# Two-layer trunk: delta-rule, HGRN and SSD mixers, cross-attention, FFNs, final norm

A Trainium2 kernel in Tile, and a series of changes to it. Each change is traced through the code, then its result is given.

The residual stream for 256 tokens stays in the four SBUF tiles `h`, and weights arrive by DMA in 4 KiB-per-partition `wr` tiles that ScalarE and VectorE split into a high and a low float32r part. `xstat` multiplies them on TensorE, three matmuls per k step and token half, into the four `acc` PSUM slots and appends the last of the three to the list `stream`. The inputs of `xstat` are held as high and low operand pairs in the 16 slots of tag `u`, while scratch lives in the tagged slots of pool `m` and in the three `mx` PSUM banks. Data and slot dependencies are tracked by the scheduler from the tile accesses. `behind` adds a NoSync edge on top of them, which places an instruction after a chosen matmul.

## The inputs

The reference program's inputs, by name, type and shape:

~~~text
x: float32 [1, 256, 2048]
mem: float32 [1, 256, 2048]
norm_mix: float32 [2, 2048]
norm_xattn: float32 [2, 2048]
norm_mem: float32 [2, 2048]
norm_ffn: float32 [2, 2048]
norm_final: float32 [2048]
hy_w_in: float32 [1, 2048, 8208]
hgrn_lb_logits: float32 [2, 1024]
hgrn_norm: float32 [1, 1024]
gdn_conv_w: float32 [1, 4, 3072]
gdn_a_log: float32 [1, 8]
gdn_dt_bias: float32 [1, 8]
gdn_norm: float32 [1, 1024]
hy_w_out: float32 [1, 2048, 2048]
ssd_w_in: float32 [1, 2048, 10304]
ssd_conv_w: float32 [1, 4, 6144]
ssd_conv_b: float32 [1, 6144]
ssd_dt_bias: float32 [1, 64]
ssd_a_log: float32 [1, 64]
ssd_d: float32 [1, 64]
ssd_norm: float32 [1, 4096]
ssd_w_out: float32 [1, 4096, 2048]
xa_wq: float32 [2, 2048, 512]
xa_wk: float32 [2, 2048, 512]
xa_wv: float32 [2, 2048, 512]
xa_wo: float32 [2, 512, 2048]
ffn_w_gate: float32 [2, 2048, 5632]
ffn_w_up: float32 [2, 2048, 5632]
ffn_w_down: float32 [2, 5632, 2048]
~~~

## The kernel

This version passes the check below.

~~~python
from contextlib import ExitStack
import numpy as np
import concourse.bass as bass
import concourse.tile as tile
from concourse import mybir
from concourse._compat import with_exitstack
F32 = mybir.dt.float32
F32R = mybir.dt.float32r
U32 = mybir.dt.uint32
I32 = mybir.dt.int32
AF = mybir.ActivationFunctionType
ALU = mybir.AluOpType
AX = mybir.AxisListType
PSUM = bass.MemoryType.PSUM
P = 128
D = 2048
T = 256
KT = D // P
DFF = 5632
EPS = 1e-6
COLS = {}
_n = 0
for _name, _w in (("norm_mix", 32), ("norm_xattn", 32), ("norm_mem", 32), ("norm_ffn", 32), ("norm_final", 16),
                  ("lb", 16), ("hgrn_norm", 8), ("gdn_conv", 96), ("gdn_norm", 8),
                  ("ssd_conv", 192), ("ssd_conv_b", 48), ("ssd_norm", 32), ("ssd_d", 32),
                  ("gdn_a_log", 8), ("gdn_dt_bias", 8), ("ssd_a_log", 64), ("ssd_dt_bias", 64)):
    COLS[_name] = (_n, _w)
    _n += _w
NCOLS = _n
C_ID, C_GT, C_LE = 0, 128, 256
C_SUM, C_REST, C_HALF = 384, 512, 640
C_LV = 768
LEVELS = (1, 2, 4, 8, 16, 32, 64)
BLOCKS = {
    "hy_w_in": [(0, KT, n, 512) for n in range(0, 8192, 512)] + [(0, KT, 8144, 64)],
    "hy_w_out": [(k, nk, n, 512) for k, nk in ((8, 4), (12, 4), (0, 4), (4, 4)) for n in range(0, D, 512)],
    "ssd_w_in": ([(0, KT, n, 512) for n in range(0, 8192, 512)] + [(0, KT, n, 512) for n in range(8192, 10240, 512)]
                 + [(0, KT, 10240, 64)]),
    "ssd_w_out": [(k, KT, n, 512) for k in (0, KT) for n in range(0, D, 512)],
    "xa_wq": [(0, KT, 0, 512)], "xa_wk": [(0, KT, 0, 512)],
    "xa_wv": [(0, KT, 0, 512)],
    "xa_wo": [(0, 4, n, 512) for n in range(0, D, 512)],
    "ffn_w_gate": [(0, KT, n, 512) for n in range(0, DFF, 512)],
    "ffn_w_up": [(0, KT, n, 512) for n in range(0, DFF, 512)],
    "ffn_w_down": ([(k, nk, n, 512) for k, nk in ((0, 16), (16, 16), (32, 12)) for n in range(0, 1536, 512)]
                   + [(0, 16, 1536, 512), (16, 16, 1536, 512)]
                   + [(32, 12, n, 256) for n in (1536, 1792)]),
}
FIRST = {}
for _name, _blocks in BLOCKS.items():
    _t = 0
    for _k, _nk, _c, _w in _blocks:
        FIRST[_name, _k, _c, _w] = _t
        _t += _nk * _w // 1024
BUFS = {"b2": 4, "tmp": 2, "sm": 2}
NCST = C_LV + 128 * len(LEVELS)
def constants():
    a = np.arange(P)[:, None]
    b = np.arange(P)[None, :]
    same = a // 64 == b // 64
    parts = [a == b, a > b, a <= b, (a <= b) & same, (a > b) & same, (a < 64) & (b >= 0)]
    for s in LEVELS:
        parts.append(((b // s) % 2 == 1) & (a // s == b // s - 1))
    return np.concatenate([p.astype(np.float32) for p in parts], axis=1)
@with_exitstack
def trunk(ctx: ExitStack, tc: tile.TileContext, A: dict, out: bass.AP):
    nc = tc.nc
    pe, act, dve, pool = nc.tensor, nc.scalar, nc.vector, nc.gpsimd
    cp = ctx.enter_context(tc.tile_pool(name="const", bufs=1))
    wp = ctx.enter_context(tc.tile_pool(name="w", bufs=4))
    up = ctx.enter_context(tc.tile_pool(name="u", bufs=16))
    mp = ctx.enter_context(tc.tile_pool(name="m", bufs=1))
    dp = ctx.enter_context(tc.tile_pool(name="d", bufs=1, space=bass.MemoryType.DRAM))
    pa = ctx.enter_context(tc.tile_pool(name="pa", bufs=4, space=PSUM))
    pt = ctx.enter_context(tc.tile_pool(name="pt", bufs=1, space=PSUM))
    pm = ctx.enter_context(tc.tile_pool(name="pm", bufs=3, space=PSUM))
    cols = cp.tile([P, NCOLS], F32, name="cols")
    nc.scalar.dma_start(cols[:, 0:KT], A["cols"][:, 0:KT])
    warm = cp.tile([P, 1], F32, name="warm")
    pool.memset(warm, 1.0)
    act.activation(warm, warm, AF.Square)
    cst = cp.tile([P, C_LV], F32, name="cst")
    ident = cst[:, C_ID:C_ID + P]
    le = cst[:, C_LE:C_LE + P]
    eps = cp.tile([P, 1], F32, name="eps")
    pool.memset(eps, EPS)
    gt, csum, rest, half = (cst[:, c:c + P] for c in (C_GT, C_SUM, C_REST, C_HALF))
    ones = cp.tile([P, 1], F32, name="ones")
    pool.memset(ones, 1.0)
    def later(ins):
        return tc.keep_in_program_order(ins)
    def constants_in():
        later(nc.sync.dma_start(cst[:, 0:C_SUM], A["cst"][:, 0:C_SUM]))
        nc.gpsimd.dma_start(cst[:, C_SUM:], A["cst"][:, C_SUM:C_LV])
        later(nc.sync.dma_start(cols[:, KT:], A["cols"][:, KT:]))
    def col(name, i=0, n=1):
        o = COLS[name][0] + i
        return cols[:, o:o + n]
    def mm(o, lhsT, rhs, start=True, stop=True):
        return pe.matmul(o, lhsT=lhsT, rhs=rhs, start=start, stop=stop, skip_group_check=True)
    def tt(e, o, a, b, op):
        e.tensor_tensor(o, a, b, op=op)
    def stt(o, a, s, b, op0, op1):
        dve.scalar_tensor_tensor(o, a, s, b, op0=op0, op1=op1)
    def t4(tag, shape, dt=F32):
        return mp.tile(shape, dt, name=tag, tag=tag, bufs=BUFS.get(tag, 1))
    def psb(shape=None):
        return pm.tile(shape or [P, 512], F32, name="mx", tag="mx")
    def log_exp_tables():
        tc.keep_in_program_order(act.preload_act_table_set("natural_log_exp_and_others"))
    def rsqrt(o, x, n, eps=EPS):
        shape = list(o.shape)
        tag = "b2" if shape[-1] > 8 else "sm"
        v, w = t4(tag, shape), t4(tag, shape)
        if isinstance(eps, float):
            dve.tensor_scalar(v, x, 1.0 / n, eps, op0=ALU.mult, op1=ALU.add)
        else:
            stt(v, x, 1.0 / n, eps, ALU.mult, ALU.add)
        dve.tensor_scalar(o.bitcast(I32), v.bitcast(I32), -0.5, float(0x5F3759DF), op0=ALU.mult, op1=ALU.add)
        for _ in range(3):
            tt(dve, w, o, o, ALU.mult)
            stt(w, w, -0.5, v, ALU.mult, ALU.mult)
            stt(o, w, 1.5, o, ALU.add, ALU.mult)
    def split(hi, lo, src):
        act.copy(hi, src)
        tt(dve, lo, src, hi.bitcast(F32), ALU.subtract)
    def wtiles(W, k0, nk, n0, n):
        step = 1024 // n
        name, layer = W
        t = FIRST[name, k0, n0, n]
        for kg in range(0, nk, step):
            raw = wp.tile([P, step, n], F32, name="wr", tag="wr", bufs=4)
            nc.sync.dma_start(raw, A[name][layer, t + kg // step].rearrange("p (k n) -> p k n", n=n))
            wh = wp.tile([P, step, n], F32R, name="wh", tag="wh")
            wl = wp.tile([P, step, n], F32R, name="wl", tag="wl")
            split(wh, wl, raw)
            for kk in range(step):
                yield kg + kk, wh[:, kk, :], wl[:, kk, :]
    def wstat(W, n0, u):
        acc = pa.tile([P, T], F32, name="acc", tag="acc")
        raw = wp.tile([P, KT, 64], F32, name="wr", tag="wr", bufs=4)
        nc.sync.dma_start(raw, A[W[0]][W[1], FIRST[W[0], 0, n0, 64]].rearrange("p (k n) -> p k n", n=64))
        for k in range(KT):
            if k % 8 == 0:
                w = wp.tile([P, 8, 2, 64], F32R, name="wh", tag="wh")
                split(w[:, :, 0], w[:, :, 1], raw[:, k:k + 8])
            for i, x in enumerate(u[k // 4]):
                mm(acc, w[:, k % 8].rearrange("p a n -> p (a n)"), x[:, k % 4, :], k == 0 and i == 0,
                   k == KT - 1 and i == 1)
        return acc
    stream, waiting = [], []
    def later_in_stream(ins, n):
        waiting.append((len(stream) + n - 1, ins))
    def xstat(W, n0, n, u, *rows):
        accs = [pa.tile([P, n], F32, name="acc", tag="acc") for _ in range(2)]
        rows = rows or ((0, KT),)
        nk = sum(r[1] for r in rows)
        tiles = (t[1:] for r in rows for t in wtiles(W, *r, n0, n))
        for k, (wh, wl) in enumerate(tiles):
            for a in range(2):
                xh = u[k // 4][0][:, k % 4, a * P:(a + 1) * P]
                xl = u[k // 4][1][:, k % 4, a * P:(a + 1) * P]
                mm(accs[a], xh, wh, k == 0, False)
                mm(accs[a], xh, wl, False, False)
                stream.append(mm(accs[a], xl, wh, False, k == nk - 1))
                for at, ins in waiting:
                    if at == len(stream) - 1:
                        behind(ins, stream[-1])
        return accs
    def utiles():
        return (up.tile([P, 4, T], F32R, name="u", tag="u"), up.tile([P, 4, T], F32R, name="u", tag="u"))
    class Lazy(list):
        def __init__(self, make):
            super().__init__()
            self.make = make
        def __getitem__(self, i):
            while len(self) <= i:
                self.make(len(self))
            return super().__getitem__(i)
    class SquareSum:
        def __init__(self):
            self.s = cp.tile([P, T], F32, name="ss", tag="ss", bufs=2)
            self.first = True
        def add(self, src):
            for i in range(2):
                q = t4("b2", [P, 2, T])
                act.activation(q, src[:, 2 * i:2 * i + 2], AF.Square)
                if self.first:
                    tt(dve, self.s, q[:, 0], q[:, 1], ALU.add)
                    self.first = False
                else:
                    tt(dve, q[:, 0], q[:, 0], q[:, 1], ALU.add)
                    tt(dve, self.s, self.s, q[:, 0], ALU.add)
        def column(self, n):
            r = cp.tile([P, 2], F32, name="r", tag="r", bufs=2)
            ps = psb([P, 2])
            for a in range(2):
                mm(ps[:, a:a + 1], self.s[:, a * P:(a + 1) * P], ones)
            rsqrt(r, ps, n)
            return r
    class Norm:
        def __init__(self, gain, load, r):
            self.gain = gain
            self.load = load
            self.u = Lazy(self.block)
            self.r = r
        def block(self, nb):
            src = self.load(nb)
            hi, lo = utiles()
            for c in range(4):
                g = col(self.gain[0], self.gain[1] + nb * 4 + c)
                act.activation(hi[:, c], src[:, c], AF.Copy, scale=g)
                stt(lo[:, c], src[:, c], g, hi[:, c].bitcast(F32), ALU.mult, ALU.subtract)
            self.u.append((hi, lo))
        def column(self):
            if callable(self.r):
                self.r = self.r()
            return self.r
    h = [cp.tile([P, 2, 512], F32, name=f"h{nb}") for nb in range(4)]
    def turned(src, i, ps=None, late=0):
        if ps is None:
            ps = psb([P, 2, T])
        for x in range(2):
            c = 2 * i + x
            for a in range(2):
                ins = pe.transpose(ps[:, x, a * P:(a + 1) * P], src[a][:, c * P:(c + 1) * P], ident)
                if late:
                    later_in_stream(ins, late)
        return ps
    class RowNorm:
        def __init__(self, gain):
            self.gain = gain
            self.u = []
            self.ss = cp.tile([P, 2, 4], F32, name="rss", tag="rss", bufs=2)
            self.r = None
        def block(self, nb, src, late=0):
            op = utiles()
            hi, lo = op
            for i in range(2):
                ps = turned((src[:, 0], src[:, 1]), i, None, late)
                for x in range(2):
                    c = 2 * i + x
                    g = col(self.gain[0], self.gain[1] + nb * 4 + c)
                    act.activation(hi[:, c], ps[:, x], AF.Copy, scale=g)
                    stt(lo[:, c], ps[:, x], g, hi[:, c].bitcast(F32), ALU.mult, ALU.subtract)
            self.u.append(op)
            self.squares(nb, src)
        def squares(self, nb, src):
            for a in range(2):
                act.activation(t4("b2", [P, 512]), src[:, a], AF.Square, accum_out=self.ss[:, a, nb:nb + 1])
        def column(self):
            if self.r is None:
                self.r = cp.tile([P, 2], F32, name="r", tag="r", bufs=2)
                s = t4("sm", [P, 2])
                dve.tensor_reduce(s, self.ss, axis=AX.X, op=ALU.add)
                rsqrt(self.r, s, D)
            return self.r
    def blk(W, nb):
        return W[nb * 512:(nb + 1) * 512, :].rearrange("(k p) t -> p k t", p=P)
    def behind(ins, other):
        tc.add_manual_dep(getattr(ins, "ins", ins), getattr(other, "ins", other).name, mybir.DependencyInfo(
            mybir.DependencyClass.NoSync, mybir.DependencyReason.DATA), reason="order")
    def project(W, u, rows, done=None, parts=None):
        for nb in range(4):
            n = 256 if nb == 3 and (W[0], rows[0][0], nb * 512, 512) not in FIRST else 512
            for c in range(0, 512, n):
                for a, acc in enumerate(xstat(W, nb * 512 + c, n, u, *rows)):
                    hb = h[nb][:, a, c:c + n]
                    tt(dve, hb, hb, acc, ALU.add)
                    if parts:
                        parts(nb, a, c, n)
            if done:
                done(nb)
    def softplus(o, x, shape):
        e = t4("b2", shape)
        w = t4("b2", shape)
        c = t4("b2", shape)
        act.activation(e, x, AF.Abs)
        act.activation(e, e, AF.Exp, scale=-1.0)
        dve.tensor_scalar(w, e, 1.0, None, op0=ALU.add)
        dve.tensor_scalar(c, w, -1.0, None, op0=ALU.add)
        tt(dve, c, e, c, ALU.subtract)
        act.activation(w, w, AF.Ln)
        act.activation(e, w, AF.Exp, scale=-1.0)
        tt(dve, c, c, e, ALU.mult)
        tt(dve, c, c, w, ALU.add)
        stt(o, x, 0.0, c, ALU.max, ALU.add)
    def conv(c, x, w):
        act.activation(c, x, AF.Copy, scale=w[:, 3:4])
        for s in range(1, 4):
            stt(c[:, s:T], x[:, 0:T - s], w[:, 3 - s:4 - s], c[:, s:T], ALU.mult, ALU.add)
    def evict(o, accs, r, func):
        with tc.high_priority():
            for a in range(2):
                act.activation(o[a], accs[a], func, scale=r[:, a:a + 1])
                if func == AF.Sigmoid:
                    stt(o[a], accs[a], r[:, a:a + 1], o[a], ALU.mult, ALU.mult)
    def rows(N, W, n0, func=AF.Copy, first=None):
        accs = xstat(W, n0, 512, N.u)
        if first:
            first()
        r = N.column()
        o = t4("raw", [P, 2, 512])
        o = [o[:, 0], o[:, 1]]
        evict(o, accs, r, func)
        return o
    def columns(N, W, n0, func=AF.Copy, first=None, late=0):
        o = rows(N, W, n0, func, first)
        for i in range(2):
            yield i, turned(o, i, pt.tile([P, 2, T], F32, name="tn", tag="tn"), late)
    def heads_by_token(N, W, n0, c0):
        s = t4("w", [P, T])
        act.copy(s, wstat(W, n0, N.u))
        ps = psb([P, 2, P])
        for a in range(2):
            pe.transpose(ps[:, a], s[:, a * P:(a + 1) * P], ident)
        o = t4("b2", [P, 2, 64 - c0])
        act.copy(o, ps[:, :, 64 + c0:P])
        tt(dve, o, o, ps[:, :, c0:64], ALU.add)
        return o
    def decays(gs, h0, pool_e):
        gs, gr = gs
        R, E = t4("tmp", [P, 4, 2, P]), t4(pool_e, [P, 4, 3, P])
        nc.gpsimd.dma_start(R, gr[h0:h0 + 4].partition_broadcast(P))
        s = gs[:, :, h0:h0 + 4].rearrange("p c m -> p m c")
        by64 = lambda x, c: x.rearrange("p m a (c i) -> p m (a c) i", i=64) if c == 4 else \
            x.rearrange("p m (c i) -> p m c i", i=64)
        tt(dve, by64(E[:, :, 0:2], 4), by64(R, 4), s[:, :, 0:4].unsqueeze(3).to_broadcast([P, 4, 4, 64]), ALU.add)
        tt(dve, by64(E[:, :, 2], 2), by64(R[:, :, 1], 2), s[:, :, 4:6].unsqueeze(3).to_broadcast([P, 4, 2, 64]), ALU.add)
        dve.tensor_scalar(E[:, :, ::2], E[:, :, ::2], 0.0, None, op0=ALU.min)
        act.activation(E, E, AF.Exp)
        return E
    def decay_parts(gT, n):
        gr, gd = t4("b2", [n, 2, P]), dp.tile([n, 2, P], F32, name=f"rows{n}")
        ps = psb([n, 2, P])
        for a in range(2):
            mm(ps[:, a], gT[:, a], csum)
        act.copy(gr, ps)
        nc.gpsimd.dma_start(gd, gr)
        gs = t4("gs", [P, 6, n])
        ps = psb([P, 6, n])
        mm(ps[:, 0:2], csum, gT)
        mm(ps[:, 2:4], rest, gT)
        mm(ps[:, 4], gt, gT[:, 0])
        mm(ps[:, 5], gt, gT[:, 0], True, False)
        mm(ps[:, 5], half, gT[:, 1], False, True)
        act.activation(gs[:, 0::4], ps[:, 0:2], AF.Copy, scale=-1.0)
        act.activation(gs[64:P, 1::4], ps[64:P, 0:2], AF.Copy, scale=-1.0)
        act.copy(gs[0:64, 1::4], ps[0:64, 2:4])
        act.copy(gs[:, 2:4], ps[:, 4:6])
        return gs, gd
    turns = []
    def head_norm(o_ps, gate, yT, eps):
        ms = cp.tile([P, 2, 4], F32, name="hms", tag="hms", bufs=1)
        for a in range(2):
            sq = t4("b2", [P, 4, P])
            act.activation(sq, o_ps[a], AF.Square)
            dve.tensor_reduce(ms[:, a], sq, axis=AX.X, op=ALU.add)
        rsqrt(ms, ms, P, eps)
        for a in range(2):
            y = t4("b2", [P, 4, P])
            for m in range(4):
                stt(y[:, m], o_ps[a][:, m], ms[:, a, m:m + 1], gate[:, a, m * P:(m + 1) * P], ALU.mult, ALU.mult)
            for m in range(4):
                ins = pe.transpose(yT[m // 2][:, m % 2, a * P:(a + 1) * P], y[:, m], ident)
                if (a, m) == (0, 0):
                    turns.append(ins)
    def head_out(yT, norm, g, home=None):
        hi, lo = home or utiles()
        for m in range(4):
            w = col(norm, g * 4 + m)
            ps = yT[m // 2][:, m % 2, :]
            act.activation(hi[:, m, :], ps, AF.Copy, scale=w)
            stt(lo[:, m, :], ps, w, hi[:, m, :].bitcast(F32), ALU.mult, ALU.subtract)
        return hi, lo
    def operand_home():
        o = up.tile([P, 2, 512], F32, name="uf", tag="u")
        pool.memset(o[:, 0, 0:1], 0.0)
        return o
    def gate_rows(N, W, n0, func=AF.Silu, tag="gate", n=512):
        o = t4(tag, [P, 2, 512]) if isinstance(tag, str) else tag
        for c in range(0, 512, n):
            accs = xstat(W, n0 + c, n, N.u)
            evict([o[:, a, c:c + n] for a in range(2)], accs, N.column(), func)
        return o
    def hybrid(N, nxt):
        W = ("hy_w_in", 0)
        lv = t4("big", [P, len(LEVELS) + 1, P])
        mask64 = lv[:, len(LEVELS), :].rearrange("p (a b) -> p a b", a=2)
        pool.memset(mask64, 1.0)
        pool.memset(mask64[:, :, 0:1], 0.0)
        def small_heads():
            ps = heads_by_token(N, W, 8144, 48)
            r = N.column()
            bt, gT = t4("bt", [P, 2, 8]), t4("gT", [P, 2, 8])
            na = cp.tile([P, 8], F32, name="na8")
            act.activation(na, col("gdn_a_log", 0, 8), AF.Exp)
            for a in range(2):
                act.activation(bt[:, a], ps[:, a, 0:8], AF.Sigmoid, scale=r[:, a:a + 1])
                stt(gT[:, a], ps[:, a, 8:16], r[:, a:a + 1], col("gdn_dt_bias", 0, 8), ALU.mult, ALU.add)
            softplus(gT, gT, [P, 2, 8])
            stt(gT, gT, -1.0, na.unsqueeze(1).to_broadcast([P, 2, 8]), ALU.mult, ALU.mult)
            return decay_parts(gT, 8), bt
        def conv_in(j, g, o):
            for i, ps in columns(N, W, 4096 + 1024 * j + 512 * g, first=constants_in if (j, g) == (1, 0) else None,
                                 late=6 if (j, g) == (0, 1) else 0):
                for x in range(2):
                    m = 2 * i + x
                    conv(o[:, m, :], ps[:, x], col("gdn_conv", 4 * (8 * j + 4 * g + m), 4))
        d_m, d_x = [dp.tile([8, P + 1, P], F32, name=f"scratch{i}", tag=f"scratch{i}") for i in range(2)]
        def square(d, a):
            return d[4 * a:4 * a + 4, 0:P, :].rearrange("m j i -> j m i")
        def blocks(d):
            v = d.rearrange("x r c -> x (r c)").rearrange("x (b q) -> x b q", b=8)[:, :, 0:16 * P]
            return v.rearrange("x b (r c) -> x b r c", c=P)[:, :, :, 0:16]
        def levels_in():
            later(nc.sync.dma_start(lv[:, 0:len(LEVELS)], A["cst"][:, C_LV:NCST].rearrange("p (l n) -> p l n", n=P)))
            zero = t4("b2", [P, 4, P])
            pool.memset(zero, 0.0)
            for a in range(2):
                nc.gpsimd.dma_start(square(d_x, a), zero)
        heads, inverse = [], []
        def gdn(g):
            kq = t4("kq", [P, 4, 2, T])
            nps = psb([P, 2, 2, 4])
            E = None
            for j, dst in ((1, 0), (0, 1)):
                c = kq[:, :, dst, :]
                conv_in(j, g, c)
                if j and not heads:
                    heads.extend(small_heads())
                elif not j:
                    E = decays(heads[0], 4 * g, "D")
                    for b in (0, 2):
                        tt(dve, E[:, :, b, :], E[:, :, b, :], le.unsqueeze(1).to_broadcast([P, 4, P]), ALU.mult)
                act.activation(c, c, AF.Silu)
                sq = t4("tmp", [P, 4, T])
                act.activation(sq, c, AF.Square)
                for a in range(2):
                    for m in range(4):
                        mm(nps[:, dst, a, m:m + 1], sq[:, m, a * P:(a + 1) * P], ones)
            if g == 0:
                levels_in()
            nv, rk = t4("nv", [P, 2, 2, 4]), t4("rk", [P, 2, 4])
            dve.tensor_scalar(nv, nps, EPS, None, op0=ALU.add)
            rsqrt(rk, nps[:, 0], 1)
            tt(dve, nv[:, 0], nv[:, 0], rk, ALU.mult)
            tt(dve, rk, rk, rk, ALU.mult)
            tt(dve, rk, rk, heads[1][:, :, 4 * g:4 * g + 4], ALU.mult)
            dve.tensor_scalar(nv[:, 1], nv[:, 1], EPS * P, None, op0=ALU.mult)
            c = t4("cv", [P, 4, T])
            conv_in(2, g, c)
            act.activation(c, c, AF.Silu)
            v = t4("vt", [P, 2, 4, P])
            for a in range(2):
                ps = psb([P, 4, P])
                for m in range(4):
                    pe.transpose(ps[:, m], c[:, m, a * P:(a + 1) * P], ident)
                tt(dve, v[:, a], ps, nv[:, 0, a].unsqueeze(2).to_broadcast([P, 4, P]), ALU.mult)
            gate = gate_rows(N, W, 7168 + 512 * g)
            M = t4("MD", [P, 4, 3, P])
            for m in range(4):
                p0 = psb([P, 2, 2, P])
                mm(p0, kq[:, m, 0, 0:P], kq[:, m])
                p1 = psb([P, 2, P])
                mm(p1, kq[:, m, 0, P:T], kq[:, m, :, P:T])
                b0, b1 = rk[:, 0, m:m + 1], rk[:, 1, m:m + 1]
                stt(M[:, m, 0:2], p0[:, 0], b0, E[:, m, 0:2], ALU.mult, ALU.mult)
                stt(M[:, m, 2], p1[:, 0], b1, E[:, m, 2], ALU.mult, ALU.mult)
                stt(E[:, m, 0:2], p0[:, 1], b0, E[:, m, 0:2], ALU.mult, ALU.mult)
                stt(E[:, m, 2], p1[:, 1], b1, E[:, m, 2], ALU.mult, ALU.mult)
            for a in range(2):
                nc.gpsimd.dma_start(square(d_m, a), M[:, :, 2 * a, :])
            U = t4("b2", [64, 16, 16])
            nc.gpsimd.dma_start(U, blocks(d_m))
            x = t4("b2", [64, 16, 16])
            w = t4("b2", [64, 16, 16])
            pool.memset(x, 0.0)
            pool.memset(x.rearrange("p a b -> p (a b)")[:, ::17], 1.0)
            for k in range(15):
                n, r = 15 - k, k + 1
                o, e = x[:, 0:r, r:16], w[:, 0:r, r:16]
                tt(dve, e, x[:, 0:r, k:r].to_broadcast([64, r, n]),
                   U[:, k:r, r:16].to_broadcast([64, r, n]), ALU.mult)
                tt(dve, o, o, e, ALU.subtract)
            X = t4("X", [P, 2, 4, P])
            XT = t4("XT", [P, 2, 4, P])
            nc.gpsimd.dma_start(blocks(d_x), x)
            for a in range(2):
                nc.gpsimd.dma_start(X[:, a], square(d_x, a))
            flat = lambda t: t.rearrange("p m j -> p (m j)")
            for a in range(2):
                dve.transpose(flat(XT[:, a]), flat(X[:, a]))
            for li, s in enumerate(LEVELS):
                if s < 16:
                    continue
                mb = lv[:, li, :].unsqueeze(1).to_broadcast([P, 4, P])
                for a in range(2):
                    B = t4("b2", [P, 4, P])
                    tt(dve, B, M[:, :, 2 * a, :], mb, ALU.mult)
                    ps = psb([P, 4, P])
                    for m in range(4):
                        ins = mm(ps[:, m], B[:, m], XT[:, a, m])
                        if (s, a, m) == (16, 0, 0):
                            inverse.append(ins)
                    R = t4("b2", [P, 4, P])
                    act.copy(R, ps)
                    pX = psb([P, 4, P])
                    for m in range(4):
                        mm(pX[:, m], R[:, m], X[:, a, m])
                    tt(dve, X[:, a], X[:, a], pX, ALU.subtract)
                    if s == 16:
                        dve.transpose(flat(XT[:, a]), flat(X[:, a]))
                    elif s == 32:
                        for b in (0, 64):
                            dve.transpose(XT[b + 32:b + 64, a, :, b:b + 32], X[b:b + 32, a, :, b + 32:b + 64])
            w = t4("w", [P, 2, 4, P])
            ps = psb([P, 4, P])
            for m in range(4):
                mm(ps[:, m], X[:, 0, m], v[:, 0, m])
            act.copy(w[:, 0], ps)
            ps = psb([P, 4, P])
            for m in range(4):
                mm(ps[:, m], M[:, m, 1], w[:, 0, m])
            tt(dve, v[:, 1], v[:, 1], ps, ALU.subtract)
            ps = psb([P, 4, P])
            for m in range(4):
                mm(ps[:, m], X[:, 1, m], v[:, 1, m])
            act.copy(w[:, 1], ps)
            return finish(g, w, gate, lambda m: E[:, m, 0], lambda m: E[:, m, 1], lambda m: E[:, m, 2], "gdn_norm", nv[:, 1])
        def finish(g, v, gate, S00, S01, S11, norm, eps, home=None):
            os = [psb([P, 4, P]) for _ in range(2)]
            for m in range(4):
                mm(os[0][:, m], S00(m), v[:, 0, m])
            for m in range(4):
                mm(os[1][:, m], S01(m), v[:, 0, m], True, False)
                mm(os[1][:, m], S11(m), v[:, 1, m], False, True)
            yT = [psb([P, 2, T]) for _ in range(2)]
            head_norm(os, gate, yT, eps)
            return head_out(yT, norm, g, home)
        def hgrn(g):
            home = None
            if g:
                home = utiles()
                for t in home:
                    pool.memset(t[:, 0, 0:1].bitcast(F32), 0.0)
            kq = t4("kq", [P, 2, 4, T])
            lf = t4("tmp", [P, 4, T])
            for i, ps in columns(N, W, 1024 + 512 * g):
                act.activation(lf[:, 2 * i:2 * i + 2], ps, AF.Sigmoid)
                act.activation(kq[:, 0, 2 * i:2 * i + 2], ps, AF.Sigmoid, scale=-1.0)
            for m in range(4):
                dve.tensor_scalar(kq[:, 0, m], kq[:, 0, m], lb[:, 1, 4 * g + m:4 * g + m + 1], None, op0=ALU.mult)
            for i, ps in columns(N, W, 512 * g, AF.Sigmoid):
                act.copy(kq[:, 1, 2 * i:2 * i + 2], ps)
            gate = gate_rows(N, W, 3072 + 512 * g, AF.Sigmoid, "gate" if g else homes[0])
            G = t4("cv", [P, 4, T])
            for m in range(4):
                l0, l1 = lb[:, 0, 4 * g + m:4 * g + m + 1], lb[:, 1, 4 * g + m:4 * g + m + 1]
                act.activation(lf[:, m], lf[:, m], AF.Ln, bias=l0, scale=l1)
                for a in range(2):
                    sl = slice(a * P, (a + 1) * P)
                    dve.tensor_tensor_scan(G[:, m, sl], lv[:, len(LEVELS), :], lf[:, m, sl], 0.0,
                                           op0=ALU.mult, op1=ALU.add)
            k, q = kq[:, 0], kq[:, 1]
            S = t4("D", [P, 12, P])
            for i in range(2):
                ps = psb([P, 4, P])
                for x in range(4):
                    m, a = i * 2 + x // 2, x % 2
                    sl = slice(a * P, (a + 1) * P)
                    mm(ps[:, x], k[:, m, sl], q[:, m, sl])
                tt(dve, S[:, 4 * i:4 * i + 4], ps, ident.unsqueeze(1).to_broadcast([P, 4, P]), ALU.mult)
            for li, s in enumerate(LEVELS):
                nb = 1024 // (2 * s)
                vw = lambda t: t.rearrange("p h (b two s) -> p (h b) two s", two=2, s=s)
                Xl = t4("tmp", [P, 4, T])
                Xv, Gv = vw(Xl), vw(G)
                ref = Gv[:, :, 0, s - 1:s].to_broadcast([P, nb, s])
                tt(dve, Xv[:, :, 0, :], ref, Gv[:, :, 0, :], ALU.subtract)
                if s < 64:
                    tt(dve, Xv[:, :, 1, :], Gv[:, :, 1, :], ref, ALU.subtract)
                    act.activation(Xl, Xl, AF.Exp)
                else:
                    act.activation(Xv[:, :, 0, :], Xv[:, :, 0, :], AF.Exp)
                    act.activation(Xv[:, :, 1, :], Gv[:, :, 1, :], AF.Exp)
                tt(dve, Xv[:, :, 0, :], Xv[:, :, 0, :], vw(k)[:, :, 0, :], ALU.mult)
                tt(dve, Xv[:, :, 1, :], Xv[:, :, 1, :], vw(q)[:, :, 1, :], ALU.mult)
                ps = psb([P, 8, 64])
                nr = P - s
                for x in range(8):
                    m, a = x // 2, x % 2
                    xa = Xl[:, m, a * P:(a + 1) * P]
                    mm(ps[0:nr, x].rearrange("p (b s) -> p b s", s=s), xa[:, 0:nr],
                       xa.rearrange("p (b two s) -> p b two s", two=2, s=s)[:, :, 1, :])
                right = lambda t: t.rearrange("p x (b two s) -> p x b two s", two=2, s=s)[:, :, :, 1, :]
                msk = right(lv[:, li, :].unsqueeze(1))
                dve.copy_predicated(right(S[:, 0:8])[0:nr], msk.to_broadcast([P, 8, 64 // s, s]).bitcast(U32)[0:nr],
                                    ps[0:nr].rearrange("p x (b s) -> p x b s", s=s))
            Xl = t4("tmp", [P, 4, T])
            G4 = G.rearrange("p h (a two s) -> p h a two s", a=2, two=2)
            tt(dve, G4[:, :, :, 1, :], G4[:, :, :, 1, :], G4[:, :, :, 0, 63:64].to_broadcast([P, 4, 2, 64]), ALU.add)
            tt(dve, Xl[:, :, 0:P], G[:, :, P - 1:P].to_broadcast([P, 4, P]), G[:, :, 0:P], ALU.subtract)
            act.activation(Xl[:, :, 0:P], Xl[:, :, 0:P], AF.Exp)
            act.activation(Xl[:, :, P:T], G[:, :, P:T], AF.Exp)
            tt(dve, Xl[:, :, 0:P], Xl[:, :, 0:P], k[:, :, 0:P], ALU.mult)
            tt(dve, Xl[:, :, P:T], Xl[:, :, P:T], q[:, :, P:T], ALU.mult)
            ps = psb([P, 4, P])
            for m in range(4):
                mm(ps[:, m], Xl[:, m, 0:P], Xl[:, m, P:T])
            act.copy(S[:, 8:12], ps)
            v = gate_rows(N, W, 2048 + 512 * g, AF.Copy, "vt" if g else homes[1]).rearrange("p a (m d) -> p a m d", m=4)
            return finish(g, v, gate, lambda m: S[:, 2 * m], lambda m: S[:, 8 + m], lambda m: S[:, 2 * m + 1],
                          "hgrn_norm", EPS, home)
        yb = [gdn(0)]
        homes = [operand_home(), operand_home()]
        at = len(stream)
        yb.append(gdn(1))
        behind(inverse[0], stream[at + 84])
        lg = col("lb", 0, 16)
        mx = cp.tile([P, 8], F32, name="lbm")
        e2 = cp.tile([P, 2, 8], F32, name="lbe")
        lb = cp.tile([P, 2, 8], F32, name="lbs")
        tt(dve, mx, lg[:, 0:8], lg[:, 8:16], ALU.max)
        tt(dve, e2, lg.rearrange("p (r c) -> p r c", r=2), mx.unsqueeze(1).to_broadcast([P, 2, 8]), ALU.subtract)
        act.activation(e2, e2, AF.Exp)
        tt(dve, mx, e2[:, 0], e2[:, 1], ALU.add)
        dve.reciprocal(mx, mx)
        tt(dve, lb[:, 0], e2[:, 0], mx, ALU.mult)
        dve.tensor_scalar(lb[:, 1], lb[:, 0], -1.0, 1.0, op0=ALU.mult, op1=ALU.add)
        Wo = ("hy_w_out", 0)
        ya = [hgrn(0)]
        at = len(stream)
        project(Wo, yb[:1], ((8, 4),))
        behind(inverse[1], stream[at + 15])
        memory_r()
        ya.append(hgrn(1))
        project(Wo, yb[1:] + ya[:1], ((12, 4), (0, 4)))
        at = len(stream)
        keys = memory_keys(0)
        behind(turns[-1], stream[at + 7])
        project(Wo, ya[1:], ((4, 4),), lambda nb: nxt.block(nb, h[nb], 5))
        return keys
    mem_r = []
    def memory_r():
        ss = cp.tile([P, 2, 4], F32, name="rss", tag="rss", bufs=2)
        mem_r.append(cp.tile([P, 2], F32, name="mem_r"))
        for nb in range(4):
            for a in range(2):
                t = t4("b2", [P, 512])
                nc.gpsimd.dma_start(t, A["mem"][a * P:(a + 1) * P, nb * 512:(nb + 1) * 512])
                act.activation(t, t, AF.Square, accum_out=ss[:, a, nb:nb + 1])
        s = t4("sm", [P, 2])
        dve.tensor_reduce(s, ss, axis=AX.X, op=ALU.add)
        rsqrt(mem_r[0], s, D)
    def memory_keys(layer):
        def load_mem(nb):
            raw = wp.tile([P, 4, T], F32, name="wr", tag="wr", bufs=4)
            nc.sync.dma_start(raw, blk(A["memT"], nb))
            return raw
        M = Norm(("norm_mem", 16 * layer), load_mem, mem_r[0])
        k = t4("X", [P, 4, T])
        for i, ps in columns(M, ("xa_wk", layer), 0):
            act.copy(k[:, 2 * i:2 * i + 2], ps)
        return M, k
    def xattn(layer, N, nxt, keys=None):
        q = t4("cv", [P, 4, T])
        for i, ps in columns(N, ("xa_wq", layer), 0):
            act.copy(q[:, 2 * i:2 * i + 2], ps)
        M, k = keys or memory_keys(layer)
        pT = [t4(tg, [P, 4, T]) for tg in ("D", "MD")]
        pr = t4("kq", [P, 2, 4, T])
        sc = float(P) ** -0.5
        sm = cp.tile([P, 2, 4], F32, name="xsm", tag="xsm")
        mx = cp.tile([P, 2, 4], F32, name="xmx", tag="xmx")
        for a in range(2):
            for i in range(2):
                ps = psb([P, 2, T])
                for x in range(2):
                    m = 2 * i + x
                    mm(ps[:, x], q[:, m, a * P:(a + 1) * P], k[:, m])
                mi = mx[:, a, 2 * i:2 * i + 2]
                dve.tensor_reduce(mi, ps, axis=AX.X, op=ALU.max)
                dve.tensor_scalar(mi, mi, -sc, None, op0=ALU.mult)
                for x in range(2):
                    m = 2 * i + x
                    act.activation(pr[:, a, m], ps[:, x], AF.Exp, bias=mx[:, a, m:m + 1], scale=sc,
                                   accum_out=sm[:, a, m:m + 1])
        for a in range(2):
            dve.reciprocal(sm[:, a], sm[:, a])
            tt(dve, pr[:, a], pr[:, a], sm[:, a].unsqueeze(2).to_broadcast([P, 4, T]), ALU.mult)
            for b in range(2):
                ps = psb([P, 4, P])
                for m in range(4):
                    pe.transpose(ps[:, m], pr[:, a, m, b * P:(b + 1) * P], ident)
                (act.copy if b else dve.tensor_copy)(pT[b][:, :, a * P:(a + 1) * P], ps)
        v = gate_rows(M, ("xa_wv", layer), 0, AF.Copy, "XT")
        hi, lo = utiles()
        for i in range(2):
            ps = psb([P, 2, T])
            for x in range(2):
                m = 2 * i + x
                for b in range(2):
                    mm(ps[:, x], v[:, b, m * P:(m + 1) * P], pT[b][:, m], x == 0 and b == 0, b == 1)
            split(hi[:, 2 * i:2 * i + 2], lo[:, 2 * i:2 * i + 2], ps)
        project(("xa_wo", layer), [(hi, lo)], ((0, 4),), lambda nb: nxt.block(nb, h[nb]))
    def ffn(layer, N, done=None, parts=None):
        b0 = 0
        for nblk in (4, 4, 3):
            hid = []
            late = None
            def turn(sg):
                hi, lo = op = utiles()
                for i in range(2):
                    split(hi[:, 2 * i:2 * i + 2], lo[:, 2 * i:2 * i + 2], turned(sg, i))
                hid.append(op)
            for b in range(b0, b0 + nblk):
                ga = xstat(("ffn_w_gate", layer), 512 * b, 512, N.u)
                r = N.column()
                sg = t4(("gate", "raw", "w")[b % 3], [P, 2, 512])
                sg = (sg[:, 0], sg[:, 1])
                for a in range(2):
                    act.activation(sg[a], ga[a], AF.Silu, scale=r[:, a:a + 1])
                if late:
                    turn(late)
                ua = xstat(("ffn_w_up", layer), 512 * b, 512, N.u)
                for a in range(2):
                    stt(sg[a], ua[a], r[:, a:a + 1], sg[a], ALU.mult, ALU.mult)
                late = sg
            turn(late)
            last = b0 + nblk == 11
            project(("ffn_w_down", layer), hid, ((4 * b0, 4 * nblk),), done if last else None, parts if last else None)
            b0 += nblk
    def ssd(N, nxt):
        W = ("ssd_w_in", 0)
        dt = t4("dt", [P, 2, 64])
        def step_sizes():
            ps = heads_by_token(N, W, 10240, 0)
            r = N.column()
            gT = t4("gT", [P, 2, 64])
            na = t4("na64", [P, 64])
            act.activation(na, col("ssd_a_log", 0, 64), AF.Exp)
            for a in range(2):
                stt(dt[:, a], ps[:, a], r[:, a:a + 1], col("ssd_dt_bias", 0, 64), ALU.mult, ALU.add)
            softplus(dt, dt, [P, 2, 64])
            stt(gT, dt, -1.0, na.unsqueeze(1).to_broadcast([P, 2, 64]), ALU.mult, ALU.mult)
            return decay_parts(gT, 64)
        gs = step_sizes()
        ssa = SquareSum()
        def bc(half):
            t = [t4(tag, [P, 4, T]) for tag in ("vt", "gate")]
            for j in range(2):
                for i, ps in columns(N, W, 8192 + 1024 * j + 512 * half):
                    for x in (2 * i, 2 * i + 1):
                        b = 32 + 8 * j + 4 * half + x
                        conv(t[j][:, x], ps[:, x % 2], col("ssd_conv", 4 * b, 4))
                        act.activation(t[j][:, x], t[j][:, x], AF.Silu, bias=col("ssd_conv_b", b))
            return t
        def group(g, bct):
            Bt, Ct = bct[0][:, g % 4, :], bct[1][:, g % 4, :]
            cb = t4("b2", [P, 3, P])
            p0 = psb([P, 2, P])
            mm(p0, Bt[:, 0:P], Ct)
            p1 = psb([P, P])
            mm(p1, Bt[:, P:T], Ct[:, P:T])
            tt(dve, cb[:, 0], p0[:, 0], le, ALU.mult)
            act.copy(cb[:, 1], p0[:, 1])
            tt(dve, cb[:, 2], p1, le, ALU.mult)
            xc = t4("cv", [P, 4, T])
            for i, px in columns(N, W, 4096 + 512 * g):
                for m in (2 * i, 2 * i + 1):
                    conv(xc[:, m], px[:, m % 2], col("ssd_conv", 4 * (4 * g + m), 4))
                    act.activation(xc[:, m], xc[:, m], AF.Silu, bias=col("ssd_conv_b", 4 * g + m))
            xd = t4("w", [P, 2, 8, 64])
            for a in range(2):
                ps = psb([P, 8, 64])
                for m in range(4):
                    pe.transpose(ps[:, 2 * m:2 * m + 2, :].rearrange("p a b -> p (a b)"),
                                 xc[:, m, a * P:(a + 1) * P], ident)
                tt(dve, xd[:, a], ps, dt[:, a, 8 * g:8 * g + 8].unsqueeze(2).to_broadcast([P, 8, 64]), ALU.mult)
            y = t4("X", [P, 4, T])
            for half in range(2):
                E = decays(gs, 8 * g + 4 * half, ("D", "MD")[half])
                tt(dve, E, E, cb.unsqueeze(1).to_broadcast([P, 4, 3, P]), ALU.mult)
                ps = psb([P, 2, T])
                for x in range(2):
                    for q in range(2):
                        for m in (2 * x, 2 * x + 1):
                            hd, o = 4 * half + m, ps[64 * (m % 2):64 * (m % 2) + 64, x, :]
                            if q:
                                mm(o[:, P:T], xd[:, 1, hd], E[:, m, 2], False, True)
                            else:
                                mm(o, xd[:, 0, hd], E[:, m, 0:2].rearrange("p a b -> p (a b)"), x == 0, False)
                for x in range(2):
                    m = 2 * half + x
                    stt(y[:, m], xc[:, m], col("ssd_d", 4 * g + m), ps[:, x], ALU.mult, ALU.add)
            for i, z in columns(N, W, 512 * g, AF.Silu):
                tt(dve, y[:, 2 * i:2 * i + 2], y[:, 2 * i:2 * i + 2], z, ALU.mult)
            hi, lo = utiles()
            for m in range(4):
                w = col("ssd_norm", 4 * g + m)
                act.activation(hi[:, m], y[:, m], AF.Copy, scale=w)
                stt(lo[:, m], y[:, m], w, hi[:, m].bitcast(F32), ALU.mult, ALU.subtract)
            ssa.add(y)
            return hi, lo
        Wo = ("ssd_w_out", 0)
        ys = []
        bct = bc(0)
        for g in range(4):
            ys.append(group(g, bct))
        kp = t4("kq", [P, 2, 2, 512])
        part = [t4("XT", [P, 2, 512]), t4("big", [P, 2, 512]), kp[:, 0], kp[:, 1]]
        for nb in range(4):
            accs = xstat(Wo, nb * 512, 512, ys)
            for a in range(2):
                act.copy(part[nb][:, a], accs[a])
        ys = []
        bct = bc(1)
        for g in range(4, 8):
            ys.append(group(g, bct))
        r = ssa.column(2 * D)
        for nb in range(4):
            accs = xstat(Wo, nb * 512, 512, ys, (KT, KT))
            for a in range(2):
                p, hb = part[nb][:, a], h[nb][:, a]
                tt(dve, p, p, accs[a], ALU.add)
                stt(hb, p, r[:, a:a + 1], hb, ALU.mult, ALU.add)
            nxt.block(nb, h[nb])
    def load_x(nb):
        raw = t4(("cv", "X", "XT", "MD")[nb], [P, 4, T])
        if nb == 0:
            nc.sync.dma_start(raw[:, 0:2], blk(A["xT"], nb)[:, 0:2])
            nc.scalar.dma_start(raw[:, 2:4], blk(A["xT"], nb)[:, 2:4])
        else:
            nc.sync.dma_start(raw, blk(A["xT"], nb))
        return raw
    def load_h():
        for nb in range(4):
            later(nc.sync.dma_start(h[nb], A["x"][:, nb * 512:(nb + 1) * 512].rearrange("(a p) c -> p a c", p=P)))
    def input_r():
        load_h()
        N = RowNorm(None)
        for nb in range(4):
            N.squares(nb, h[nb])
        return N.column()
    N0 = Norm(("norm_mix", 0), load_x, input_r)
    N0.u[0]
    N1 = RowNorm(("norm_xattn", 0))
    keys = hybrid(N0, N1)
    N2 = RowNorm(("norm_ffn", 0))
    xattn(0, N1, N2, keys)
    N3 = RowNorm(("norm_mix", 16))
    ffn(0, N2, lambda nb: N3.block(nb, h[nb]))
    N4 = RowNorm(("norm_xattn", 16))
    ssd(N3, N4)
    N5 = RowNorm(("norm_ffn", 16))
    xattn(1, N4, N5)
    gain = [t4(tg, [P, 2, 512]) for tg in ("XT", "vt")]
    for i in range(2):
        later(nc.sync.dma_start(gain[i], A["gain"][:, i * 1024:(i + 1) * 1024].rearrange("p (b c) -> p b c", b=2)))
    fs = cp.tile([P, 2, 4], F32, name="rss", tag="rss", bufs=2)
    fl = t4("sm", [P, 2])
    def final(nb, a, c, n):
        hb = h[nb][:, a, c:c + n]
        if nb == 2 and a == 0:
            log_exp_tables()
        act.activation(t4("b2", [P, n]), hb, AF.Square,
                       accum_out=fl[:, a:a + 1] if c else fs[:, a, nb:nb + 1])
        tt(dve, hb, hb, gain[nb // 2][:, nb % 2, c:c + n], ALU.mult)
    ffn(1, N5, None, final)
    r = cp.tile([P, 2], F32, name="r", tag="r", bufs=2)
    dve.tensor_reduce(r, fs, axis=AX.X, op=ALU.add)
    tt(dve, r, r, fl, ALU.add)
    act.activation(r, r, AF.Ln, bias=eps, scale=1.0 / D)
    act.activation(r, r, AF.Exp, scale=-0.5)
    for nb in range(4):
        for a in range(2):
            hb = h[nb][:, a]
            if (nb, a) in ((0, 1), (2, 0), (3, 0)):
                act.activation(hb, hb, AF.Copy, scale=r[:, a:a + 1])
            else:
                dve.tensor_scalar(hb, hb, r[:, a:a + 1], None, op0=ALU.mult)
        nc.sync.dma_start(out[:, nb * 512:(nb + 1) * 512].rearrange("(a p) c -> p a c", p=P), h[nb])
def layout(inputs):
    f = {k: np.asarray(v) for k, v in inputs.items()}
    def c(a):
        return a.reshape(-1, P).T
    def row(a):
        return np.broadcast_to(a.reshape(1, -1), (P, a.size))
    def cw(a):
        k, n = a.shape
        return a.reshape(k, n // P, P).transpose(2, 1, 0).reshape(P, -1)
    def tiles(w):
        k, n = w.shape
        return w.reshape(-1, 1024 // n, P, n).transpose(0, 2, 1, 3).reshape(-1, P, 1024)
    parts = {
        "norm_mix": c(f["norm_mix"]), "norm_xattn": c(f["norm_xattn"]), "norm_mem": c(f["norm_mem"]),
        "norm_ffn": c(f["norm_ffn"]),
        "norm_final": c(f["norm_final"]), "lb": c(f["hgrn_lb_logits"]), "hgrn_norm": c(f["hgrn_norm"][0]),
        "gdn_conv": cw(f["gdn_conv_w"][0]), "gdn_norm": c(f["gdn_norm"][0]), "ssd_conv": cw(f["ssd_conv_w"][0]),
        "ssd_conv_b": c(f["ssd_conv_b"][0]), "ssd_norm": c(f["ssd_norm"][0]),
        "ssd_d": c(np.repeat(f["ssd_d"][0], 64)),
        "gdn_a_log": row(f["gdn_a_log"]), "gdn_dt_bias": row(f["gdn_dt_bias"]),
        "ssd_a_log": row(f["ssd_a_log"]), "ssd_dt_bias": row(f["ssd_dt_bias"]),
    }
    cols = np.concatenate([parts[n] for n in COLS], axis=1)
    arrays = {"xT": f["x"][0].T, "x": f["x"][0], "mem": f["mem"][0], "memT": f["mem"][0].T, "cols": cols,
              "cst": constants(), "gain": np.broadcast_to(f["norm_final"], (P, D))}
    for n, blocks in BLOCKS.items():
        arrays[n] = np.stack([np.concatenate([tiles(w[P * k:P * (k + nk), c:c + m]) for k, nk, c, m in blocks])
                              for w in f[n]])
    return {n: np.ascontiguousarray(a) for n, a in arrays.items()}
def kernel(**inputs):
    import concourse.bacc as bacc
    from concourse.bass_utils import run_bass_kernel_spmd
    arrays = layout(inputs)
    nc = bacc.Bacc("TRN2", target_bir_lowering=False, num_devices=1)
    A = {n: nc.dram_tensor(f"in_{n}", a.shape, mybir.dt.from_np(a.dtype), kind="ExternalInput").ap()
         for n, a in arrays.items()}
    out = nc.dram_tensor("out", (T, D), F32, kind="ExternalOutput").ap()
    with tile.TileContext(nc, schedule_with_timeline_sim=True) as tc:
        trunk(tc, A, out)
    r = run_bass_kernel_spmd(nc, [{f"in_{n}": a for n, a in arrays.items()}], core_ids=[0])
    return np.ascontiguousarray(r.results[0]["out"]).reshape(1, T, D)
~~~

## The check

Each version is built for the chip and then run in the instruction-level simulator with its race detector on. The run must end, and the outputs must be finite and agree with the reference within bounds. A version can fail by a data race (a PSUM bank conflict among them), a semaphore race, a deadlock, NaN or inf, wrong values, a read of memory that it has not written, or a refusal by the build. The simulator fills memory that was never written with NaN and refuses most reads of bytes that still belong to an earlier tile. Tile gives a tile its slot at its first write; tiles of one tag take their slots in the order in which the code first writes them, while other ready work may be reordered; a deadlock over slots is found when the kernel is built.

## Change 1, to the kernel above

This one passes the check and is taken as given; a later change starts from it.

~~~diff
--- before.py
+++ after.py
@@ -904,8 +904,8 @@
         "ssd_a_log": row(f["ssd_a_log"]), "ssd_dt_bias": row(f["ssd_dt_bias"]),
     }
     cols = np.concatenate([parts[n] for n in COLS], axis=1)
-    arrays = {"xT": f["x"][0].T, "x": f["x"][0], "mem": f["mem"][0], "memT": f["mem"][0].T, "cols": cols,
-              "cst": constants(), "gain": np.broadcast_to(f["norm_final"], (P, D))}
+    arrays = {"xT": f["x"][0].T, "x": f["x"][0], "mem": f["mem"][0], "memT": f["mem"][0].T, "cols": cols, "cst": constants(),
+              "gain": np.broadcast_to(f["norm_final"], (P, D))}
     for n, blocks in BLOCKS.items():
         arrays[n] = np.stack([np.concatenate([tiles(w[P * k:P * (k + nk), c:c + m]) for k, nk, c, m in blocks])
                               for w in f[n]])
~~~

## Change 2, to the kernel above

~~~diff
--- before.py
+++ after.py
@@ -163,9 +163,6 @@
                 mm(accs[a], xh, wh, k == 0, False)
                 mm(accs[a], xh, wl, False, False)
                 stream.append(mm(accs[a], xl, wh, False, k == nk - 1))
-                for at, ins in waiting:
-                    if at == len(stream) - 1:
-                        behind(ins, stream[-1])
         return accs
     def utiles():
         return (up.tile([P, 4, T], F32R, name="u", tag="u"), up.tile([P, 4, T], F32R, name="u", tag="u"))
@@ -199,7 +196,7 @@
             rsqrt(r, ps, n)
             return r
     class Norm:
-        def __init__(self, gain, load, r):
+        def __init__(self, gain, load, r=None):
             self.gain = gain
             self.load = load
             self.u = Lazy(self.block)
~~~

The change deletes the loop in `xstat` that called `behind` for the entries of `waiting`, and gives the `r` argument of `Norm` a default of `None`. Two things are to be checked: whether the transposes recorded by `later_in_stream` need nothing beyond their data and slot dependencies to be right, and whether every `Norm` whose `column()` is read is still given an `r`.

`turned` reads `src[a]` and writes `ps`. In `columns` the source is the `raw` tile that `evict` wrote and `ps` is the single `tn` slot. In `RowNorm.block` the source is `h[nb]`, written by the `tt` of `project`, and `ps` is one of three `mx` slots. The scheduler records these accesses itself, and it frees each slot after the `conv`, `act.activation` or `stt` that reads it. `behind` asks only for `mybir.DependencyClass.NoSync`, an order added to those edges. With the loop gone, `waiting` still grows and nothing reads it. Slots of a tag are still granted in code order, and a removed edge adds no wait, so no circle can form and every transpose still reads finished data.

`Norm` is constructed at two places. `N0 = Norm(("norm_mix", 0), load_x, input_r)` passes a function that `column` calls. `memory_keys` passes `mem_r[0]`, and `hybrid` runs `memory_r()`, which appends it, before `memory_keys(0)`. The call for layer 1 comes later still. The default `None` is never taken.

Verdict: it passes the check.

Result: the version passed the check.

## Change 3, on top of change 1

~~~diff
--- before.py
+++ after.py
@@ -646,10 +646,10 @@
         ss = cp.tile([P, 2, 4], F32, name="rss", tag="rss", bufs=2)
         mem_r.append(cp.tile([P, 2], F32, name="mem_r"))
         for nb in range(4):
-            for a in range(2):
-                t = t4("b2", [P, 512])
-                nc.gpsimd.dma_start(t, A["mem"][a * P:(a + 1) * P, nb * 512:(nb + 1) * 512])
-                act.activation(t, t, AF.Square, accum_out=ss[:, a, nb:nb + 1])
+            t = t4("b2", [P, 2, 512])
+            nc.gpsimd.dma_start(t, A["mem"][:, nb * 512:(nb + 1) * 512].rearrange("(a p) c -> p a c", p=P))
+            for a in range(2):
+                act.activation(t[:, a], t[:, a], AF.Square, accum_out=ss[:, a, nb:nb + 1])
         s = t4("sm", [P, 2])
         dve.tensor_reduce(s, ss, axis=AX.X, op=ALU.add)
         rsqrt(mem_r[0], s, D)
~~~

The change makes `memory_r` load both row halves of `A["mem"]` with one DMA per block into a `[P, 2, 512]` tile of tag `b2`. Two things are to be checked: whether row `a * P + p` of `A["mem"]` lands in `t[p, a]`, and whether the SBUF pools still fit a partition with the four `b2` slots sized for the largest tile of that tag.

`rearrange("(a p) c -> p a c", p=P)` splits the row index as a · 128 + p, so that row lands in `t[p, a]`, and `act.activation` sums the squares of `t[:, a]` into `ss[:, a, nb:nb + 1]`. The data placement is right.

`BUFS` gives `b2` four slots, each sized for the largest tile of the tag. The other `b2` tiles reach 512 floats, 2 KiB per partition; `[P, 2, 512]` is 1024 floats, 4 KiB, so the tag grows from 8 to 16 KiB. Pool `m` also holds `tmp` 8, `kq` 8, `D` and `MD` 12, and eight 4 KiB tags (`big`, `cv`, `X`, `XT`, `vt`, `gate`, `raw`, `w`) 32 KiB. That is 76 KiB before its small tags.

The Trainium skill's SBUF page leaves about 208 KiB usable per partition. `up` takes 16 × 4 = 64, `wp` takes 3 × 4 × 4 = 48, and `const` takes over 23 (`h` 16, `cols` 2.8, `cst` 3, `ss` 2). Fewer than 73 KiB remain, and 76 do not fit, so pool `m` cannot be placed.

Verdict: the build refuses it.

Result: the version was refused by the build.

~~~text
ValueError: Not enough space for pool "m" with 78.96875 kb per partition, max_allocated=0 in MemoryType.SB. There was 71.5 kb per partition left
  Pool allocated at kernel.py:72
  line 922, in kernel: trunk(tc, A, out)
~~~

## Change 4, to the kernel above

~~~diff
--- before.py
+++ after.py
@@ -304,10 +304,10 @@
         o = [o[:, 0], o[:, 1]]
         evict(o, accs, r, func)
         return o
-    def columns(N, W, n0, func=AF.Copy, first=None, late=0):
+    def columns(N, W, n0, func=AF.Copy, first=None):
         o = rows(N, W, n0, func, first)
         for i in range(2):
-            yield i, turned(o, i, pt.tile([P, 2, T], F32, name="tn", tag="tn"), late)
+            yield i, turned(o, i, pt.tile([P, 2, T], F32, name="tn", tag="tn"))
     def heads_by_token(N, W, n0, c0):
         s = t4("w", [P, T])
         act.copy(s, wstat(W, n0, N.u))
@@ -402,12 +402,11 @@
             stt(gT, gT, -1.0, na.unsqueeze(1).to_broadcast([P, 2, 8]), ALU.mult, ALU.mult)
             return decay_parts(gT, 8), bt
         def conv_in(j, g, o):
-            for i, ps in columns(N, W, 4096 + 1024 * j + 512 * g, first=constants_in if (j, g) == (1, 0) else None,
-                                 late=6 if (j, g) == (0, 1) else 0):
+            for i, ps in columns(N, W, 4096 + 1024 * j + 512 * g, first=constants_in if (j, g) == (1, 0) else None):
                 for x in range(2):
                     m = 2 * i + x
                     conv(o[:, m, :], ps[:, x], col("gdn_conv", 4 * (8 * j + 4 * g + m), 4))
-        d_m, d_x = [dp.tile([8, P + 1, P], F32, name=f"scratch{i}", tag=f"scratch{i}") for i in range(2)]
+        d_m, d_x, d_t = [dp.tile([8, P + 1, P], F32, name=f"scratch{i}", tag=f"scratch{i}") for i in range(3)]
         def square(d, a):
             return d[4 * a:4 * a + 4, 0:P, :].rearrange("m j i -> j m i")
         def blocks(d):
@@ -417,8 +416,9 @@
             later(nc.sync.dma_start(lv[:, 0:len(LEVELS)], A["cst"][:, C_LV:NCST].rearrange("p (l n) -> p l n", n=P)))
             zero = t4("b2", [P, 4, P])
             pool.memset(zero, 0.0)
-            for a in range(2):
-                nc.gpsimd.dma_start(square(d_x, a), zero)
+            for d in (d_x, d_t):
+                for a in range(2):
+                    nc.gpsimd.dma_start(square(d, a), zero)
         heads, inverse = [], []
         def gdn(g):
             kq = t4("kq", [P, 4, 2, T])
@@ -473,24 +473,23 @@
                 nc.gpsimd.dma_start(square(d_m, a), M[:, :, 2 * a, :])
             U = t4("b2", [64, 16, 16])
             nc.gpsimd.dma_start(U, blocks(d_m))
-            x = t4("b2", [64, 16, 16])
+            x = t4("b2", [64, 2, 16, 16])
             w = t4("b2", [64, 16, 16])
             pool.memset(x, 0.0)
-            pool.memset(x.rearrange("p a b -> p (a b)")[:, ::17], 1.0)
+            pool.memset(x[:, 0].rearrange("p a b -> p (a b)")[:, ::17], 1.0)
             for k in range(15):
                 n, r = 15 - k, k + 1
-                o, e = x[:, 0:r, r:16], w[:, 0:r, r:16]
-                tt(dve, e, x[:, 0:r, k:r].to_broadcast([64, r, n]),
+                o, e = x[:, 0, 0:r, r:16], w[:, 0:r, r:16]
+                tt(dve, e, x[:, 0, 0:r, k:r].to_broadcast([64, r, n]),
                    U[:, k:r, r:16].to_broadcast([64, r, n]), ALU.mult)
                 tt(dve, o, o, e, ALU.subtract)
+            dve.tensor_copy(x[:, 1].rearrange("p a b -> p b a"), x[:, 0])
             X = t4("X", [P, 2, 4, P])
             XT = t4("XT", [P, 2, 4, P])
-            nc.gpsimd.dma_start(blocks(d_x), x)
-            for a in range(2):
-                nc.gpsimd.dma_start(X[:, a], square(d_x, a))
-            flat = lambda t: t.rearrange("p m j -> p (m j)")
-            for a in range(2):
-                dve.transpose(flat(XT[:, a]), flat(X[:, a]))
+            for q, (d, t) in enumerate(((d_x, X), (d_t, XT))):
+                nc.gpsimd.dma_start(blocks(d), x[:, q])
+                for a in range(2):
+                    nc.gpsimd.dma_start(t[:, a], square(d, a))
             for li, s in enumerate(LEVELS):
                 if s < 16:
                     continue
@@ -508,12 +507,13 @@
                     pX = psb([P, 4, P])
                     for m in range(4):
                         mm(pX[:, m], R[:, m], X[:, a, m])
+                    if s < 64:
+                        pT = psb([P, 4, P])
+                        for m in range(4):
+                            mm(pT[:, m], X[:, a, m], R[:, m])
                     tt(dve, X[:, a], X[:, a], pX, ALU.subtract)
-                    if s == 16:
-                        dve.transpose(flat(XT[:, a]), flat(X[:, a]))
-                    elif s == 32:
-                        for b in (0, 64):
-                            dve.transpose(XT[b + 32:b + 64, a, :, b:b + 32], X[b:b + 32, a, :, b + 32:b + 64])
+                    if s < 64:
+                        tt(dve, XT[:, a], XT[:, a], pT, ALU.subtract)
             w = t4("w", [P, 2, 4, P])
             ps = psb([P, 4, P])
             for m in range(4):
~~~

The change builds `XT` from a third scratch `d_t` and a matmul update `pT` in place of `dve.transpose`, and drops `late` from `columns`. Two things are to be checked: whether `pT` reads `X[:, a]` before its update and equals the transpose of `pX`, and whether `d_t` is zero outside the diagonal blocks when `XT` is loaded from it.

`mm(pX[:, m], R[:, m], X[:, a, m])` gives RᵀX, and `mm(pT[:, m], X[:, a, m], R[:, m])` gives XᵀR, its transpose. Both stand before `tt(dve, X[:, a], X[:, a], pX, ALU.subtract)`, so the tracked write-after-read edge holds that update behind them. `dve.tensor_copy` writes each block transposed into `x[:, 1]`, so `XT` starts as the transpose of `X`, and `XT` minus `pT` is the transpose of the new `X`. After the `ps` products at s = 64 `XT` is not read again and its update is skipped. In the three `mx` slots `ps` frees after `act.copy(R, ps)`, and `pX` and `pT` free after their `tt`. `x` is now 512 floats, 2 KiB, which is the size `b2` already had. Dropping `late` only takes NoSync edges away.

`levels_in` runs in `gdn(0)` and writes `zero` to `square(d, a)` for `d_x` and `d_t` and both halves, all 128 rows of the eight matrices. `blocks(d)` then steps 129 · 128 / 8 = 2064 = 16 · 128 + 16 elements, so it touches only the diagonal 16 × 16 blocks. The scratches are pool tiles, so zeroing, block write and load are ordered by tracking. `gdn(1)` rewrites the same blocks, and the rest stays zero.

Verdict: it passes the check.

Result: the version passed the check.

## Change 5, on top of change 4

~~~diff
--- before.py
+++ after.py
@@ -304,10 +304,10 @@
         o = [o[:, 0], o[:, 1]]
         evict(o, accs, r, func)
         return o
-    def columns(N, W, n0, func=AF.Copy, first=None):
+    def columns(N, W, n0, func=AF.Copy, first=None, late=0):
         o = rows(N, W, n0, func, first)
         for i in range(2):
-            yield i, turned(o, i, pt.tile([P, 2, T], F32, name="tn", tag="tn"))
+            yield i, turned(o, i, pt.tile([P, 2, T], F32, name="tn", tag="tn"), late)
     def heads_by_token(N, W, n0, c0):
         s = t4("w", [P, T])
         act.copy(s, wstat(W, n0, N.u))
@@ -402,7 +402,8 @@
             stt(gT, gT, -1.0, na.unsqueeze(1).to_broadcast([P, 2, 8]), ALU.mult, ALU.mult)
             return decay_parts(gT, 8), bt
         def conv_in(j, g, o):
-            for i, ps in columns(N, W, 4096 + 1024 * j + 512 * g, first=constants_in if (j, g) == (1, 0) else None):
+            for i, ps in columns(N, W, 4096 + 1024 * j + 512 * g, first=constants_in if (j, g) == (1, 0) else None,
+                                 late=6 if (j, g) == (0, 1) else 0):
                 for x in range(2):
                     m = 2 * i + x
                     conv(o[:, m, :], ps[:, x], col("gdn_conv", 4 * (8 * j + 4 * g + m), 4))
~~~

The change gives `columns` its `late` argument back, and `conv_in` passes 6 for `(j, g) == (0, 1)`, so those transposes are ordered behind a later matmul of `stream`. Two things are to be checked: whether that matmul depends on nothing that waits for the `raw` or `tn` tiles of those transposes, and whether the `mx` tiles, `pT` included, still get slots under the added order.

With `at` the length of `stream` before `gdn(1)`, `conv_in(1, 1)` and `conv_in(0, 1)` each append 32 entries. The eight transposes of the latter are therefore recorded for at + 64 + 5, which is k = 2, a = 1 of the product in `conv_in(2, 1)`. That matmul reads `N.u`, complete since `gdn(0)`, and its weight tiles. Its `acc` pair is the third of `gdn(1)`; of four slots it takes those of `conv_in(1, 1)`, freed by that product's `evict`. The waiting `raw` and `tn` are needed by the later `evict`, transposes and `conv`, and not by that matmul, so the edge closes no circle.

The `mx` slots go out in code order, and every `mx` tile of `gdn(0)`, `pT` included, precedes `nps` of `gdn(1)`. `inverse[0]` waits for `stream[at + 84]`, k = 10, a = 0 of the same product, which needs no `mx` tile. In the level loop `act.copy` frees `ps`, and the two `tt` free `pX` and `pT`, so three slots suffice. The late transposes write `tn`, so `nps` can hold its slot until they have fed its sums.

Verdict: it passes the check.

Result: the version passed the check.
